# A change to a kernel

A Trainium2 kernel in raw Bass. Each change is traced through the code before it is run; then its result is given, and at the end why.

## The inputs

From the reference program:

~~~python
D_MODEL = 1024
BATCH = 1
SEQ = 512
DEPTH = 1
D_RNN = 1280
RNN_BLOCKS = 10
RNN_BW = D_RNN // RNN_BLOCKS
CONV_W = 4
LRU_C = 8.0
N_HEADS = 8
HEAD_DIM = 128
D_ATT = N_HEADS * HEAD_DIM
KV_RANK = 256
IDX_HEADS = 8
IDX_DIM = 64
TOPK_MAX = 256
Q_BLOCK = 128
IDX_SCALE = IDX_DIM ** -0.5 * IDX_HEADS ** -0.5
ATT_SCALE = HEAD_DIM ** -0.5
N_GROUPS = 4
EXP_PER_GROUP = 8
N_EXPERTS = N_GROUPS * EXP_PER_GROUP
TOP_K_INNER = 2
D_EXPERT = 512
MOE_BLOCK = 128
N_BRANCH = 2
EPS = 1e-6
SPLITS = (D_RNN, D_RNN, D_ATT, KV_RANK, IDX_HEADS * IDX_DIM, IDX_DIM, IDX_HEADS, N_BRANCH * D_MODEL)
D_IN = sum(SPLITS)
DEPTH_2 = 2
GRID_W = 64
NA_HEADS = 8
NA_HEAD_DIM = 64
NA_WIDTH = NA_HEADS * NA_HEAD_DIM
NA_WIN_ROWS = 8
NA_WIN_COLS = 16
NA_COL_BLOCK = NA_WIN_COLS
NA_KEY_COL_BLOCK = 2 * NA_WIN_COLS
DIFF_HEADS = 4
DIFF_HEAD_DIM = 64
DIFF_QK_WIDTH = DIFF_HEADS * 2 * DIFF_HEAD_DIM
DIFF_V_WIDTH = DIFF_HEADS * 2 * DIFF_HEAD_DIM
MLA_HEADS = 8
MLA_NOPE_DIM = 64
MLA_V_DIM = 64
def setup_inputs(seed=0):
    out = dict(first_inputs(seed))
    for name, value in second_inputs(seed + 1).items():
        if name != "x":
            out[name + "_2"] = value
    return out
def setup_inputs(seed=0):
    import zlib
    import numpy as np
    out = dict(_drawn_inputs(seed))
    spreads = {}
    factors = {'b_mod': 3.206,
     'norm1_g': 5.235,
     'conv_b': 6.79,
     'b_rg_a': 8.0,
     'b_rg_x': 8.0,
     'kv_norm_g': 8.0,
     'norm2_g': 7.306,
     'b_group': 7.373,
     'b_expert': 8.0,
     'final_g': 5.48,
     'b_gate_2': 8.0,
     'na_rpb_2': 8.0,
     'diff_lambda_2': 6.224,
     'diff_subln_g_2': 8.0,
     'mla_q_norm_g_2': 8.0,
     'mla_kv_norm_g_2': 8.0,
     'w_mla_qb_2': 5.013,
     'w_mla_kvb_2': 2.988}
    for name, (base, spread) in spreads.items():
        noise = np.random.default_rng([zlib.crc32(name.encode()), seed]).standard_normal(out[name].shape)
        drawn = base * np.exp(spread * noise) if base else spread * noise
        out[name] = __import__('jax').numpy.asarray(drawn.astype(out[name].dtype))
    for name, factor in factors.items():
        out[name] = (out[name] * factor).astype(out[name].dtype)
    return out
~~~

## The kernel

This version passes the check below. Parts that the changes do not touch are left out, as marked.

~~~python
from contextlib import ExitStack
import math
import numpy as np
import concourse.bass as bass
from concourse import mybir
P = 128
SEQ = 512
D = 1024
DC = D // P
NQB = SEQ // P
D_RNN = 1280
RC = D_RNN // P
CONV_W = 4
LRU_C = 8.0
HEADS = 8
KV_RANK = 256
KVC = KV_RANK // P
IDX_HEADS = 8
IDX_DIM = 64
IDX_SCALE = IDX_DIM ** -0.5 * IDX_HEADS ** -0.5
# ... lines 21 to 26 left out
EPS = 1e-6
# ... lines 28 to 46 left out
NA_KEYS = [(0, 2), (0, 3), (1, 4), (2, 4)]
# ... lines 48 to 112 left out
class Bank:
    def __init__(self, ps, banks, full, free):
        self.ps, self.banks, self.full, self.free = ps, banks, full, free
        self.made, self.took = 0, 0
    def claim(self, pe):
        if self.made >= 2:
            pe.wait_ge(self.free, self.made - 1)
        b = self.banks[self.made % 2]
        self.made += 1
        return self.ps[:, b, :]
    def take(self, eng):
        b = self.banks[self.took % 2]
        self.took += 1
        eng.wait_ge(self.full, self.took)
        return self.ps[:, b, :]
def build(nc, xT, crow, wmod, wrest, wfirst, wlayers, consts, vectors, brow, frow, lamv, rpb, w13, w2, out):
# ... lines 129 to 132 left out
    unsplit = [("rg", "ckv"), ("uk", "att_out")]
# ... lines 134 to 137 left out
    order = {slot: q for q, slot in enumerate(split)}
    def split_no(slot):
        return order.get(slot)
    with ExitStack() as ctx:
# ... lines 142 to 156 left out
        def V(name):
            a, b = vcol[name]
            return vec[:, a:b]
        ident, ones = K("ident"), K("ones")
# ... lines 161 to 170 left out
        a1, a2, s_abs, s_z, s_zz, hsp, hbx = sm(8), sm(8), sm(RC), sm(RC), sm(RC), sm(RC), sm(RC)
        wi_s = sm(NQB * IDX_HEADS)
# ... lines 173 to 179 left out
        s_int = sm(RC).bitcast(I32)
# ... lines 181 to 183 left out
        xr = at("xr", 96, [P, RC, SEQ + CONV_W])
        rnn = at("rnn", 117, [P, RC, SEQ])
        lru_a = at("lru_a", 137, [P, RC, SEQ])
        lru_t = at("lru_t", 157, [P, 2, 3, SEQ])
        qi = at("qi", 169, [P, 4, SEQ])
        ki = at("ki", 177, [P, SEQ])
        ckv = at("ckv", 179, [P, KVC, SEQ])
        sqb = at("sqb", 183, [P, 2, SEQ])
# ... lines 192 to 198 left out
        mixT = at("mixT", 137, [P, DC, SEQ])
        gb = at("gb", 153, [P, DC, SEQ])
        PT = at("PT", 169, [P, NQB, SEQ])
# ... lines 202 to 208 stand in the diff
        big = at("big", 152, [P, MOE_EXTRA * EXPERTS])
        tixI = at("tixI", 157, [P, 2 * NQB], I32)
        destI = at("destI", 157.125, [P, 2 * NQB], I32)
# ... lines 212 to 247 left out
        ml_gate = [sg[:, 0, :], sg[:, 1, :], sg3[:], P2[:, 3, :], sqb[:, 0, :], sqb[:, 1, :], acc[:], K("dist")[:, 0:SEQ]]
        cq = at("cq", 137, [P, MQC, SEQ])
        ckv2 = at("ckv2", 143, [P, KVC, SEQ])
# ... lines 251 to 269 left out
        ps = ctx.enter_context(nc.psum_tensor("ps", [P, 8, SEQ], F32))
# ... lines 271 to 275 left out
        A = Bank(ps, (0, 1), sem("a_full"), sem("a_free"))
        B = Bank(ps, (2, 3), sem("b_full"), sem("b_free"))
# ... lines 278 to 287 left out
        ckv_rdy = sem("ckv_rdy")
        mix2_rdy = sem("mix2_rdy")
        ix_score, ix_rel, ix_acc = (sem(n) for n in ("ix_score", "ix_rel", "ix_acc"))
# ... lines 291 to 340 left out
        def said(ins):
            if plan["owed"]:
                ins.then_inc(w_used, 1)
                plan["owed"] -= 1
# ... lines 345 to 353 left out
        def tile3(pe, bank, c0, hi, lo, nk, m=P, wait=None):
            for k in range(nk):
                wh, wl = chunk(pe, c0 + k)
# ... lines 357 to 362 left out
        def squares_pe(pe, n):
            cnt["sq_p"] += n
            pe.wait_ge(sq_added, cnt["sq_p"])
            b = B.claim(pe)
            for s in range(NQB):
                ins = pe.matmul(b[:, s:s + 1], acc[:, s * P:(s + 1) * P], ones[:, 0:1], start=True, stop=True)
            ins.then_inc(B.full, 1)
        def spread_pe(pe):
            cnt["nv_p"] += 1
            pe.wait_ge(inv_rdy, cnt["nv_p"])
            b = B.claim(pe)
            for s in range(NQB):
                ins = pe.matmul(b[:, s * P:(s + 1) * P], n_inv[:, s:s + 1].broadcast_to((P, P)), ident, start=True, stop=True)
            ins.then_inc(B.full, 1)
        def norm_pe(pe, n):
            squares_pe(pe, n)
            spread_pe(pe)
        def squares(act, X, n, wait=None):
            for c in range(n):
# ... lines 382 to 386 left out
                act.activation(sqb[:, k % 2, :], X[:, c, :], ACT.Square).then_inc(squared, 1)
                cnt["sq_a"] += 1
        def weights_hi(act, c, ahead=2):
# ... lines 390 to 392 left out
            while cnt["hi"] < min(upto, len(split)) and split[cnt["hi"]] < min(slot + SLOTS - 1, end):
# ... lines 394 to 397 left out
                act.activation(w_hi[:, q % HI_SLOTS, :], wring[:, home(g), :], ACT.Copy).then_inc(hi_rdy, 1)
# ... lines 399 to 431 left out
        def root(act):
            cnt["nv_a"] += 1
            act.wait_ge(norm_var, cnt["nv_a"])
            act.activation(n_inv, n_rec, ACT.Sqrt).then_inc(norm_rstd, 1)
# ... lines 436 to 448 left out
        def inverse_root(dve, width, eps):
            b = B.take(dve)
            dve.tensor_scalar(n_var, b[:, 0:NQB], 1.0 / width, eps, ALU.mult, ALU.add).then_inc(B.free, 1)
            dve.wait_ge(B.free, B.took)
            root_of_var(dve)
# ... lines 454 to 462 left out
        def spread(dve):
            dve.tensor_copy(rstd, B.take(dve)).then_inc(B.free, 1)
            dve.wait_ge(B.free, B.took)
        def inverse_var(dve, width, eps):
            inverse_root(dve, width, eps)
            spread(dve)
        rstd = acc[:]
# ... lines 470 to 492 left out
        def norm_in_step(dve, where, to, g, b):
# ... lines 494 to 513 left out
            for m in range(3):
                STT(out=hT[:, m, :], in0=hT[:, m, :], scalar=DN_ALPHA, in1=B.take(dve), op0=ALU.mult, op1=ALU.add).then_inc(B.free, 1)
# ... lines 516 to 530 left out
            for m in range(3, DC):
                square_in(m - 1)
                TT(hT[:, m, :], B.take(dve), hT[:, m, :], ALU.add).then_inc(dev_rdy, 1)
# ... lines 534 to 552 left out
            for c in range(DC):
# ... lines 554 to 556 left out
                y = hT[:, c, :] if to is None else x_lo_f[to][:, c, :]
                STT(out=y, in0=hT[:, c, :], scalar=g[:, c:c + 1], in1=ps[:, 7, :], op0=ALU.mult, op1=ALU.mult).then_inc(t_rdy, 1)
            cnt["t_d"] += DC
        def scale_split(dve, X, to, g, b, rdy, scale=None):
            scale = rstd if scale is None else scale
            def low(c):
                t = x_lo_f[to][:, c, :]
                dve.wait_ge(y_hi_rdy, cnt["t_d"] + c + 1)
                dve.scalar_tensor_tensor(out=x_lo[to][:, c, :], in0=t, scalar=b[:, c:c + 1], in1=x_hi[:, c, :].bitcast(F32),
                                         op0=ALU.add, op1=ALU.subtract).then_inc(rdy, 1)
            for c in range(DC):
                y = x_lo_f[to][:, c, :]
                dve.scalar_tensor_tensor(out=y, in0=X[:, c, :], scalar=g[:, c:c + 1], in1=scale, op0=ALU.mult, op1=ALU.mult).then_inc(t_rdy, 1)
# ... lines 570 to 574 left out
        names = {"lg": 144, "gmax": 4, "w": 32, "wm": 4, "goh": 16, "gd": 16, "ge": 16, "es": 32, "m1": 4, "m2": 4,
                 "oh1": 32, "oh2": 32, "d": 4, "ex": 4, "gw": 4, "p1": 4, "M1": 128, "M2": 128, "M": 128, "pos": 128,
                 "run": 128, "q0": 8, "cts": 32, "nb": 32, "cum": 32, "st": 32, "bq": 256, "be": MOE_EXTRA, "pos8": K2, "e8": K2, "st8": K2,
                 "q8": K2, "c8": K2, "blk8": K2, "half8": K2, "slot8": K2, "qI": 32}
# ... lines 579 to 585 stand in the diff
                t, u = divmod(i - start, units)
                if not 0 <= t < tiles:
                    return
                if u == 0:
                    state["bank"] = A.claim(pe)
                n = DC // units
                for k in range(u * n, (u + 1) * n):
                    wh, wl = chunk(pe, c0 + t * DC + k)
                    said(pe.matmul(state["bank"], wh, x[0][:, k, :], start=(k == 0), stop=False))
                    pe.matmul(state["bank"], wh, x[1][:, k, :], start=False, stop=False)
                    ins = pe.matmul(state["bank"], wl, x[0][:, k, :], start=False, stop=(k == DC - 1))
                if u == units - 1:
                    ins.then_inc(A.full, 1)
            return fill
        def units_pe(pe, units, ready, Pb=Pb, fill=None):
            U = len(units)
            for i in range(U + 3):
                if i < U:
                    u = units[i]
                    k = cnt["pv"] + i
                    ready(i)
                    if k >= 2:
                        pe.wait_ge(exp_done, k - 1)
                    ins = pe.matmul(ps[:, 4 + k % 2, 0:u["nk"] * P], u["q"], u["k"], start=True, stop=True)
                    ins.then_inc(sc_rdy, 1)
                if fill is not None:
                    fill(i)
                if 2 <= i < U + 2:
                    u = units[i - 2]
                    k = cnt["pv"] + i - 2
                    if u["summed"]:
                        pe.wait_ge(exp_done, k + 1)
                    else:
                        cnt["scaled"] += 1
                        pe.wait_ge(p_norm, cnt["scaled"])
                    if k >= 2:
                        pe.wait_ge(pt_rdy, k - 1)
                    for j in range(u["nk"]):
                        ins = pe.transpose(ps[:, 6 + k % 2, j * P:(j + 1) * P], Pb[:, k % 3, j * P:(j + 1) * P], ident)
                    ins.then_inc(turned, 1)
                if i >= 3 and "sum" in units[i - 3]:
                    pe.wait_ge(pt_rdy, cnt["pv"] + i - 2)
                    units[i - 3]["sum"](pe)
            cnt["pv"] += U
        def units_dve(dve, units, Pb=Pb, Lb=Lb, between=None):
# ... lines 631 to 638 left out
            def divide(h, q):
                r, n = 64 * (h % 2), slice(q * P, (q + 1) * P)
                if q == 0:
                    at_work["b"] = B.take(dve)
                b, to = at_work["b"], o2[r:r + 64, h // 2, n]
                after(dve, dve.reciprocal(to, b[64 - r:P - r, n]), dve_step, "dstep")
                ins = dve.tensor_tensor(to, b[r:r + 64, n], to, ALU.mult)
# ... lines 646 to 648 left out
            for i, u in enumerate(units):
# ... lines 650 to 654 left out
                if "bias" in u:
# ... lines 656 to 658 left out
                    after(dve, dve.scalar_tensor_tensor(out=Lb[:, k % 2, 0:n], in0=s, scalar=u["scale"], in1=b,
                                                        op0=ALU.mult, op1=ALU.add), dve_step, "dstep")
                    dve.reduce_max(m, Lb[:, k % 2, 0:n], AX_X, negate=True).then_inc(mx_rdy, 1)
                else:
                    after(dve, dve.reduce_max(m, s, AX_X, negate=True), dve_step, "dstep")
                    dve.tensor_scalar(m, m, u["scale"], None, ALU.mult).then_inc(mx_rdy, 1)
# ... lines 665 to 671 left out
            if units[0]["summed"]:
                for q in range(U - 7, U - 4):
                    divide(q // 4, q % 4)
                dve.tensor_copy(o2[64:P, 3, :], B.take(dve)[64:P, :]).then_inc(B.free, 1)
                dve.wait_ge(B.free, B.took)
            cnt["dv2"] += U
        def units_act(act, units, sums, Pb=Pb, PTs=(PT,), Lb=Lb, gates=None, between=None, pv_before=None):
# ... lines 679 to 687 left out
            for i in range(U + 3):
                if i < U:
# ... lines 690 to 696 left out
                    if u["summed"]:
                        act.activation(Pb[:, k % 3, 0:n], src, ACT.Exp, bias=negmax[:, k % 4:k % 4 + 1], scale=sc).then_inc(exp_done, 1)
# ... lines 699 to 703 left out
                if 2 <= i < U + 2:
# ... lines 705 to 708 left out
                    act.activation(PTs[u["h"] % len(PTs)][:, 0:u["nk"], u["qb"] * P:(u["qb"] + 1) * P], t, ACT.Copy).then_inc(pt_rdy, 1)
# ... lines 710 to 715 left out
        def na_units():
            units, i0 = [], 0
            for h in range(HEADS):
# ... lines 719 to 725 left out
                def total(pe, h=h, r=r):
                    b = B.claim(pe)
                    x, width = PT2s[h % 2], max(hi - lo for lo, hi in NA_KEYS)
# ... lines 729 to 761 left out
        dsa = []
# ... lines 763 to 785 left out
        def layer_pe(pe, l):
# ... lines 787 to 791 left out
            def values(c0, wait=None):
                for group in ((0, 1), (2,), (3,)):
                    b = {j: A.claim(pe) for j in group}
                    for k in range(DC):
                        c = c0 + 4 * k
                        if k < DC // 2 or group[-1] == NQB - 1:
                            wh, wl = chunk(pe, c, 4)
                        else:
                            if group[0] == 0 and k == DC // 2:
                                pe.wait_ge(lo_rdy, split_no(c // CHUNKS) + 1)
                            wh, wl = views(c, 4)
                        if group[0] == 0 and wait is not None:
                            wait(k)
                        for j in group:
                            xh, xl = (x[:, k, j * P:(j + 1) * P] for x in xa)
# ... lines 807 to 815 left out
            units_pe(pe, na_units(), lambda i: pe.wait_ge(A.free, A.made) if i == 0 else None, P2, woven(pe, base["na_g"], xa, DC, 3, 4))
# ... lines 817 to 828 left out
            pe.wait_ge(B.free, B.made)
            pe.wait_ge(roped, l * 16 + 8)
            U = len(pairs)
            fill = woven(pe, base["df_g"], xa, DC, 1, 2)
# ... lines 833 to 878 left out
            pe.wait_ge(lat_rdy, (l + 1) * (MQC + KVC))
            for h in range(HEADS):
                tile(pe, A.claim(pe)[0:MLA_QK, :], base["qb"] + h * MQC, cq, MQC, MLA_QK).then_inc(A.full, 1)
# ... lines 882 to 884 left out
            for h in range(0, HEADS, 2):
                tile(pe, A.claim(pe), base["kvb_k"] + (h // 2) * KVC, ckv2, KVC).then_inc(A.full, 1)
# ... lines 887 to 896 left out
            units_pe(pe, mla_units(), lambda i: pe.wait_ge(A.free, A.made) if i == 0 else None, P2,
# ... lines 898 to 907 left out
            for k in range(DC):
                pe.wait_ge(x_rdy, 2 * DC * l + DC + k + 1)
                for n, b in enumerate(first):
                    wh, wl = chunk(pe, base["ffn_in"] + 2 * k + n)
# ... lines 912 to 925 left out
        def layer_act(act, l):
            def copy(to, n=P):
                act.activation(to, A.take(act)[0:n, :], ACT.Copy).then_inc(A.free, 1)
            base = {name: end1 + l * size2 + c for name, c in two.items()}
            def gate(to, branch, m):
                act.activation(to, A.take(act), ACT.Tanh, scale=0.5, bias=half_b[l][:, branch * DC + m:branch * DC + m + 1]).then_inc(A.free, 1)
# ... lines 932 to 964 left out
            for i in range(U + 3):
# ... lines 966 to 974 left out
                if 2 <= i < U + 2:
# ... lines 976 to 978 left out
                    act.activation(PT2s[h % 2][:, :, qb * P:(qb + 1) * P], ps[:, 6 + k % 2, :].rearrange("p (j q) -> p j q", q=P),
                                   ACT.Copy).then_inc(pair_pt, 1)
# ... lines 981 to 1017 left out
            for h in range(0, HEADS, 2):
                b = A.take(act)
                act.activation(k96[0:64, h, :], b[0:64, :], ACT.Copy)
                act.activation(k96[0:64, h + 1, :], b[64:P, :], ACT.Copy).then_inc(A.free, 1)
# ... lines 1022 to 1026 left out
            for m in range(DC):
                act.wait_ge(branches_in, l * DC + m + 1)
                act.activation(m_hi[:, m, :], uT[:, m, :], ACT.Copy, scale=0.5).then_inc(m_hi_rdy, 1)
# ... lines 1030 to 1033 left out
            for m in range(FFC):
                weights_hi(act, base["ffn_in"] + 2 * m * DC)
                act.activation(g_f[:, m, :], A.take(act), ACT.Silu).then_inc(A.free, 1)
# ... lines 1037 to 1039 left out
            else:
                for c in range(DC):
                    act.wait_ge(t_rdy, cnt["t_a"] + c + 1)
                    act.activation(hT[:, c, :], hT[:, c, :], ACT.Identity, bias=V(f"ln2_b{l}")[:, c:c + 1]).then_inc(out_rdy, 1)
        def layer_dve(dve, l):
            step = lambda ins: after(dve, ins, dve_step, "dstep")
            TT, TS, STT = dve.tensor_tensor, dve.tensor_scalar, dve.scalar_tensor_tensor
            def merge(n, m):
                k = (3 * l + n) * DC + m
                g = (uT[:, m, :], df_gate[:, m, :], ml_gate[m])[n]
                STT(out=g, in0=g, scalar=1.0, in1=B.take(dve), op0=ALU.add, op1=ALU.mult).then_inc(B.free, 1)
# ... lines 1051 to 1068 left out
            def rope(x, to, cos, sin, n=P):
                step(TT(to, x, cos, ALU.mult))
                TT(x, B.take(dve)[0:n, :] if n != 32 else B.take(dve)[64:MLA_QK, :], sin, ALU.mult).then_inc(B.free, 1)
                dve.wait_ge(B.free, B.took)
                return TT(to, to, x, ALU.add)
            a = A2 + l * A_LAYER
# ... lines 1075 to 1105 left out
            for h in range(4):
# ... lines 1107 to 1109 left out
                inverse_var(dve, P, EPS)
                STT(out=o2[:, h, :], in0=o2[:, h, :], scalar=subg[:, l:l + 1], in1=rstd, op0=ALU.mult, op1=ALU.mult).then_inc(o_rdy, 1)
            dve.wait_ge(A.free, a)
            a += MQC + KVC + 1 + EARLY
            dve.wait_ge(o_rdy, 4 * (l + 1))
            heads_split()
            for n, parts in enumerate(MIXED):
                for kind, m in parts:
                    if kind == "o":
                        merge(1, m)
                if n in (1, 3):
                    sum_squares(dve, (MQC, KVC)[n // 2])
                    inverse_root(dve, (MQ_RANK, KV_RANK)[n // 2], EPS)
                elif n in (2, 4):
                    X, c_n, g = ((cq, MQC, V(f"mq_g{l}")), (ckv2, KVC, V(f"mkv_g{l}")))[n // 4]
                    spread(dve)
                    for c in range(c_n):
                        STT(out=X[:, c, :], in0=X[:, c, :], scalar=g[:, c:c + 1], in1=rstd, op0=ALU.mult, op1=ALU.mult).then_inc(lat_rdy, 1)
            x = krT[64:MLA_QK, :]
            t = raw[64:MLA_QK, 0, :]
            TT(t, B.take(dve)[64:MLA_QK, :], K("sin_m")[64:MLA_QK, :], ALU.mult).then_inc(B.free, 1)
# ... lines 1131 to 1146 left out
            norm_in_step(dve, 0, 1, V(f"ln1_g{l}"), V(f"ln1_b{l}"))
            for m in range(FFC):
                dve.wait_ge(A.free, a + m + 1)
                TT(g_f[:, m, :], B.take(dve), g_f[:, m, :], ALU.mult).then_inc(B.free, 1)
                dve.wait_ge(B.free, B.took)
                step(dve.tensor_copy(g_hi[:, m, :], g_f[:, m, :]))
                TT(g_lo[:, m, :], g_f[:, m, :], g_hi[:, m, :].bitcast(F32), ALU.subtract).then_inc(hid_rdy, 1)
            a += FFC
            assert a == A2 + (l + 1) * A_LAYER, (a, A2, A_LAYER)
            norm_in_step(dve, 1, 0 if l < LAYERS - 1 else None, V(f"ln2_g{l}"), V(f"ln2_b{l}"))
        A2 = RC + 2 * RC + KVC + 4 + 1 + 1 + RC + 2 * DC + HEADS + HEADS + 2 * NQB + HEADS + 1 + 2 * NQB
        A_LAYER = 4 + 8 + DC + 4 + 8 + 4 + DC + MQC + KVC + 1 + HEADS + HEADS // 2 + NQB + DC + FFC
        B2 = 2 + DC + 2 + DC + DC + 1 + 1 + 1
        B_MLA = HEADS + DC + 8 + 2 * 4 + DC + 2 * 2 + 1 + HEADS
        B_LAYER = B_MLA + HEADS + DC + DC + FFC + DC
        cnt["rp"] = 0
        block = ctx.enter_context(nc.Block())
        @block.sync
        def _(sp):
# ... lines 1166 to 1172 left out
            for s in range(n_slots1):
# ... lines 1174 to 1181 left out
                if 0 <= n < MOD_SLOTS:
                    for m in range(n, n + 2):
                        if n == 0:
                            sp.wait_ge(h_rdy, RC)
# ... lines 1186 to 1194 left out
            def part2(p, a, src):
                for j in range(2):
                    if not (isinstance(p, int) and p == 0):
                        sp.wait_ge(used2[a], 2 * p + j - 1)
                    elif 6 * a + 4 + j == router:
                        sp.wait_ge(A.free, A_ROWS + 1)
# ... lines 1201 to 1235 left out
        def _(pool):
# ... lines 1237 to 1245 left out
            def gather(p, rows):
                if p >= 1:
                    pool.wait_ge(xt_full, p)
                pool.indirect_dma_start(xs[:], None, u_rows, bass.IndirectOffsetOnAxis(ap=rows, axis=0)).then_inc(xs_in, 16)
# ... lines 1250 to 1283 left out
            for l in range(LAYERS):
# ... lines 1285 to 1289 left out
                def near_bias(h):
# ... lines 1291 to 1298 left out
                    for n, (lo, hi) in enumerate(NA_KEYS):
# ... lines 1300 to 1306 left out
                def norm_lo(to):
                    for c in range(DC):
                        cnt["lo_p"] = cnt.get("lo_p", DC * 2) + 1
                        pool.wait_ge(y_hi_rdy, cnt["lo_p"])
                        pool.tensor_tensor(x_lo[to][:, c, :], x_lo_f[to][:, c, :], x_hi[:, c, :].bitcast(F32), ALU.subtract).then_inc(x_rdy, 1)
# ... lines 1312 to 1328 left out
        def _(act):
# ... lines 1330 to 1332 left out
            act.activation(s_abs, V("lam"), ACT.Abs).then_inc(sp_rdy, 1)
# ... lines 1334 to 1336 left out
            root(act)
            norm_hi(act, (mod, 1))
            for n in range(RC):
                weights_hi(act, one["xr"] + n * DC)
                b = A.take(act)
                act.activation(xr[:, n, CONV_W - 1:CONV_W - 1 + SEQ], b, ACT.Copy)
                if n >= 2:
                    act.wait_ge(conv_rdy, n - 1)
                act.activation(ps[:, 4 + n % 2, :], b, ACT.Identity, scale=V("conv_w")[:, (CONV_W - 1) * RC + n:(CONV_W - 1) * RC + n + 1],
                               bias=V("conv_b")[:, n:n + 1]).then_inc(A.free, 1)
            def decay(n):
                act.wait_ge(gate_s, n + 1)
                act.activation(xr[:, n, 0:SEQ], lru_a[:, n, :], ACT.Tanh, scale=0.5).then_inc(gate_t, 1)
            for n in range(RC):
# ... lines 1351 to 1353 left out
                act.activation(lru_t[:, n % 2, 0, :], A.take(act), ACT.Sigmoid, bias=V("b_rg_a")[:, n:n + 1]).then_inc(A.free, 1)
                act.activation(lru_t[:, n % 2, 1, :], A.take(act), ACT.Tanh, scale=0.5, bias=hbx[:, n:n + 1]).then_inc(A.free, 1)
                if n >= 1:
                    decay(n - 1)
            decay(RC - 1)
            act.wait_ge(gate_t, RC)
            for n in range(RC):
                act.activation(lru_a[:, n, :], lru_a[:, n, :], ACT.Exp, scale=-1.0).then_inc(decay_rdy, 1)
            def square_root(n):
                act.wait_ge(gated_x, RC)
                if n >= 2:
                    act.wait_ge(h_rdy, n - 1)
                act.activation(ps[:, 2 + n % 2, :], xr[:, n, 0:SEQ], ACT.Copy)
                r = ps[:, 4 + n % 2, :]
                act.activation(r, xr[:, n, 0:SEQ], ACT.Sqrt).then_inc(lru_sqrt, 1)
                act.wait_ge(lru_sqrt, n + 1)
                act.activation(ps[:, 6 + n % 2, :], r, ACT.Square).then_inc(root_sq, 1)
            def gelu(n):
                weights_hi(act, one["gr"] + n * DC)
# ... lines 1373 to 1387 stand in the diff
            act.wait_ge(A.free, A.took)
            for n in range(RC):
# ... lines 1390 to 1410 stand in the diff
                act.activation(qT[:, h, :], A.take(act), ACT.Copy).then_inc(A.free, 1)
            for h in range(HEADS):
                act.activation(kT[:, h, :], A.take(act), ACT.Copy).then_inc(A.free, 1)
            for s in range(NQB):
                for n in range(2):
                    act.activation(vS[:, s, n * SEQ:(n + 1) * SEQ], A.take(act), ACT.Copy).then_inc(A.free, 1)
            def att_out(u):
                b = A.take(act)
                act.activation(a_hi[:, u["h"], :], b, ACT.Copy)
                act.activation(qT[:, u["h"], :], b, ACT.Copy).then_inc(A.free, 1)
            units_act(act, dsa, att_out, Lb=Lb1,
# ... lines 1422 to 1425 left out
            for c in range(DC):
                squares(act, hT[:, c:c + 1, :], 1, lambda _: act.wait_ge(h1_rdy, c + 1))
                act.activation(uT[:, c, :], hT[:, c, :], ACT.Copy, scale=a2[:, c:c + 1]).then_inc(u_rdy, 1)
            root(act)
            logits = A.take(act)
            act.activation(logT[0:GROUPS + EXPERTS, :], logits[0:GROUPS + EXPERTS, :], ACT.Copy)
            act.activation(logT[64:64 + GROUPS + EXPERTS, :], logits[64:64 + GROUPS + EXPERTS, :], ACT.Copy).then_inc(A.free, 1)
            act.wait_ge(inv_rdy, cnt["nv_a"])
            for r in range(NQB):
                for n in range(2):
                    act.activation(u_tok[:, r, n * SEQ:(n + 1) * SEQ], A.take(act), ACT.Copy, scale=n_inv[:, r:r + 1]).then_inc(A.free, 1)
                act.wait_ge(A.free, A_ROWS + 1 + 2 * r + 2)
# ... lines 1438 to 1484 left out
            root(act)
            act.wait_ge(v_scale, 1)
            act.activation(y_tok[:, 0, 0, :], y_tok[:, 0, 0, :], ACT.Identity, scale=n_inv[:, 0:1], bias=v_off[:, 0:1]).then_inc(v_rdy, 1)
            for c in range(DC):
                act.wait_ge(v_turned, c + 1)
                for to in (x_hi, x_lo_f[0]):
                    ins = act.activation(to[:, c, :], ps[:, c, :], ACT.Identity, scale=V("ln_in_g")[:, c:c + 1], bias=V("ln_in_b")[:, c:c + 1])
# ... lines 1492 to 1498 left out
        def _(dve):
# ... lines 1500 to 1512 left out
            step(dve.tensor_tensor(mod[:, 0:16], mod[:, 0:16], V("b_mod")[:, 0:16], ALU.add))
            dve.scalar_tensor_tensor(out=a1, in0=mod[:, 8:16], scalar=1.0, in1=V("norm1_g"), op0=ALU.add, op1=ALU.mult).then_inc(a_coef, 1)
            dve.wait_ge(a_coef, 1)
            inverse_var(dve, D, EPS)
            scale_split(dve, hT, 1, a1, mod, u_rdy)
            dve.tensor_scalar(hbx, V("b_rg_x"), 0.5, None, ALU.mult)
            after(dve, dve.tensor_scalar(hsp, V("lam"), -1.0, 0.0, ALU.mult, ALU.max), dve_step, "dstep")
# ... lines 1520 to 1541 left out
            cw = V("conv_w")
            dve.wait_ge(pad_rdy, 1)
            for n in range(RC):
                dve.wait_ge(A.free, n + 1)
                for w in range(CONV_W - 1):
                    taps = ps[:, 4 + n % 2, :]
                    ins = dve.scalar_tensor_tensor(out=taps if w < CONV_W - 2 else rnn[:, n, :], in0=xr[:, n, w:w + SEQ],
                                                   scalar=cw[:, w * RC + n:w * RC + n + 1], in1=taps, op0=ALU.mult, op1=ALU.add)
# ... lines 1550 to 1552 left out
            for n in range(RC):
                t = lru_t[:, n % 2]
                dve.wait_ge(A.free, RC + 2 * n + 2)
# ... lines 1556 to 1558 left out
            dve.wait_ge(gated_x, RC)
            a_free_gr = RC + 2 * RC + KVC + 4 + 1 + 1
            def gated_h(n):
                dve.wait_ge(A.free, a_free_gr + n + 1)
# ... lines 1563 to 1580 left out
                dve.tensor_tensor_scan(x, a, r, 0.0, ALU.mult, ALU.add).then_inc(h_rdy, 1)
            behind = {5: (0,), 6: (1, 2), 7: (3, 4), 8: (5, 6), 9: (7, 8, 9)}
            for n in range(RC):
                recur(n)
# ... lines 1585 to 1594 stand in the diff
                o, n = qb * (qb + 1) // 2, (qb + 1) * P
                w = sel[:, o:o + qb + 1, :].rearrange("p j q -> p (j q)")
# ... lines 1597 to 1605 stand in the diff
            for n in range(MOD_SLOTS):
                dve.wait_ge(rest_mod_in[n % 2], 16 * (n // 2 + 1))
# ... lines 1608 to 1613 stand in the diff
            step(dve.tensor_tensor(mod[:, 16:48], mod[:, 16:48], V("b_mod")[:, 16:48], ALU.add))
            dve.scalar_tensor_tensor(out=a2, in0=mod[:, 32:40], scalar=1.0, in1=V("norm2_g"), op0=ALU.add, op1=ALU.mult).then_inc(a_coef, 1)
            dve.wait_ge(rest_in, 16)
            c0 = K("causal")
# ... lines 1618 to 1631 left out
                ins = dve.tensor_scalar(works[qb], works[qb], TAKEN, -1.0, ALU.is_equal, ALU.add)
            after(dve, ins, dve_step, "dstep")
            for qb in range(1, NQB):
# ... lines 1635 to 1641 stand in the diff
            dve.wait_ge(B.free, B.took)
            dve.wait_ge(A.free, A_ATT)
            for h in range(HEADS):
                dve.tensor_tensor(a_lo[:, h, :], qT[:, h, :], a_hi[:, h, :].bitcast(F32), ALU.subtract).then_inc(a_lo_rdy, 1)
            for m in range(DC):
                dve.tensor_tensor(gb[:, m, :], B.take(dve), gb[:, m, :], ALU.mult).then_inc(B.free, 1)
# ... lines 1648 to 1651 left out
            for m in range(DC):
                if m == 0:
                    dve.wait_ge(x_back, 16)
                dve.scalar_tensor_tensor(out=hT[:, m, :], in0=B.take(dve), scalar=mod[:, 16 + m:17 + m], in1=xS[:, m, :],
# ... lines 1656 to 1659 left out
                if m == DC - 2:
                    dve.memset(hid[MOE_ROWS:P, :, :], 0.0)
                    dve.memset(logT[32:64, :], 0.0)
                    after(dve, dve.tensor_tensor(both[:], ident[:, 0:GROUPS + EXPERTS], ident[:, 64:64 + GROUPS + EXPERTS], ALU.add), dve_step, "dstep")
# ... lines 1664 to 1666 left out
            inverse_root(dve, D, EPS)
# ... lines 1668 to 1672 left out
            b = B.take(dve)
# ... lines 1674 to 1708 left out
            def whole(to, x, by, n):
                q = T("qI").bitcast(I32)[:, 0:n]
                step(TS(q, x, 1.0 / by, None, ALU.mult))
                step(dve.tensor_copy(to, q))
                step(STT(out=T("w")[:, 0:n], in0=to, scalar=float(by), in1=x, op0=ALU.mult, op1=ALU.is_gt))
                step(TT(to, to, T("w")[:, 0:n], ALU.subtract))
# ... lines 1715 to 1717 left out
            def chosen(to, by):
                step(TT(T("bq").rearrange("p (c e) -> p c e", e=EXPERTS), m3, by.unsqueeze(1).broadcast_to((P, K2, EXPERTS)), ALU.mult))
                step(dve.reduce_sum(T(to), T("bq").rearrange("p (c e) -> p c e", e=EXPERTS), AX_X))
            chosen("e8", K("block")[:, 0:EXPERTS])
            step(TS(T("e8"), T("e8"), float(MOE_ROWS), None, ALU.mult))
            b = B.take(dve)
# ... lines 1724 to 1848 left out
            step(TS(n_rec, h_sq, LN_EPS / D, LN_EPS * EPS, ALU.mult, ALU.add))
# ... lines 1850 to 1867 left out
            for l in range(LAYERS):
# ... lines 1869 to 1871 left out
                step(TS(subg[:, l:l + 1], V(f"subln{l}"), 1.0 - init, None, ALU.mult))
                step(TS(half_b[l], V(f"b_gate{l}"), 0.5, None, ALU.mult))
# ... lines 1874 to 1876 left out
        def _(pe):
            pe.wait_ge(const_in, 16)
            norm_pe(pe, DC)
            u = x_hi, x_lo[1]
            for n in range(RC):
                tile3(pe, A.claim(pe), one["xr"] + n * DC, *u, DC, wait=(lambda k: pe.wait_ge(u_rdy, k + 1)) if n == 0 else None).then_inc(A.full, 1)
            for n in range(RC):
                pe.wait_ge(conv_rdy, n + 1)
                for g in range(2):
                    b = A.claim(pe)
                    w = chunk(pe, one["rg"] + 2 * n + g)
                    said(pe.matmul(b[:, 0:SEQ // 2], w, rnn[:, n, 0:SEQ // 2], start=True, stop=True))
                    pe.matmul(b[:, SEQ // 2:], w, rnn[:, n, SEQ // 2:], start=True, stop=True).then_inc(A.full, 1)
            for m in range(KVC):
                tile3(pe, A.claim(pe), one["ckv"] + m * DC, *u, DC).then_inc(A.full, 1)
            for m in range(4):
                tile3(pe, A.claim(pe), one["qi"] + m * DC, *u, DC).then_inc(A.full, 1)
# ... lines 1894 to 1918 stand in the diff
            pe.wait_ge(ckv_rdy, KVC)
            for m in range(HEADS):
                tile(pe, A.claim(pe), one["uk"] + m * KVC, ckv, KVC).then_inc(A.full, 1)
            for s in range(NQB):
                for n in range(2):
                    b = A.claim(pe)
                    for k in range(KVC):
                        w = chunk(pe, one["uv"] + (2 * k + n) * 4, 4)
                        ins = pe.matmul(b, ckv[:, k, s * P:(s + 1) * P], w, start=(k == 0), stop=(k == KVC - 1))
                        if k < KVC - 1:
                            said(ins)
                    ins.then_inc(A.full, 1)
            pe.wait_ge(gh_rdy, RC)
            rnn_bank = {}
            def rnn_out(i):
                m, u = divmod(i, 4)
                if m < DC:
                    if u == 0:
                        rnn_bank[m] = B.claim(pe)
                    for k in range((0, 3, 6, 8)[u], (3, 6, 8, RC)[u]):
                        ins = pe.matmul(rnn_bank[m], chunk(pe, one["rnn_out"] + m * RC + k), rnn[:, k, :], start=(k == 0), stop=(k == RC - 1))
                        if k < RC - 1:
# ... lines 1941 to 1947 stand in the diff
            for m in range(DC):
                tile3(pe, B.claim(pe), one["out"] + m * DC, mix_hi, mix_lo, DC,
                      wait=(lambda k: pe.wait_ge(mix2_rdy, k + 1)) if m == 0 else None).then_inc(B.full, 1)
            assert A.made == A_ROWS
# ... lines 1952 to 1955 left out
            for k in range(DC):
                said(pe.matmul(ps[0:N, 7, 0:1], w[:, k * N:(k + 1) * N], mod[:, 24 + k:25 + k], start=(k == 0), stop=False))
            pe.matmul(ps[0:N, 7, 0:1], browS, ones[0:1, 0:1], start=False, stop=True).then_inc(shift_sum, 1)
            b = A.claim(pe)
            for k in range(DC):
                if k == DC - 2:
                    squares_pe(pe, DC)
# ... lines 1963 to 1966 left out
            def rows_turned(r, n):
                b = A.claim(pe)
                for c in range(4):
                    ins = pe.transpose(b[:, c * P:(c + 1) * P], uT[:, 4 * n + c, r * P:(r + 1) * P], ident)
                ins.then_inc(A.full, 1)
            rows_turned(0, 0)
            pe.wait_ge(A.free, A_ROWS + 1)
# ... lines 1974 to 1977 left out
            pe.matmul(b[:, NQB * N:(NQB + 1) * N], shift_e[0:N, :].broadcast_to((N, P)), ident[0:N, 0:N], start=True, stop=True).then_inc(B.full, 1)
# ... lines 1979 to 1991 left out
            pe.wait_ge(A.free, A.made)
            pe.wait_ge(B.free, B.made)
            def turn_x(p):
                pe.wait_ge(xs_in, 16 * p + 16)
                for c in range(DC):
                    ins = pe.transpose(ps[:, c // 4, (c % 4) * P:(c % 4 + 1) * P], xs[:, c * P:(c + 1) * P], ident)
# ... lines 1998 to 2008 left out
            def down(p, a):
                pe.wait_ge(hid_done, 2 * p + a + 1)
                for c in range(4):
                    ins = pe.transpose(ps[:, 4, c * P:(c + 1) * P], hid[:, a, c * P:(c + 1) * P], ident)
# ... lines 2013 to 2025 left out
            def h1_rows_turned(i):
                pe.wait_ge(h1_kept, i + 1)
                r, n = divmod(i, 2)
                for c in range(4):
                    ins = pe.transpose(ps[:, 7, c * P:(c + 1) * P], hT[:, 4 * n + c, r * P:(r + 1) * P], ident)
# ... lines 2031 to 2095 left out
def _wide(w, width=P):
# ... lines 2097 to 2150 left out
def _arrays(i):
# ... lines 2152 to 2155 left out
    parts = {n: _chunks(part[n]) for n in ("xr", "gr", "q", "ckv", "qi", "mg")}
# ... lines 2157 to 2172 left out
    for l in range(LAYERS):
# ... lines 2174 to 2176 left out
        parts = {n: _chunks(part[n]) for n in ("na_qk", "df_qk", "cq", "mckv")}
# ... lines 2178 to 2188 left out
        qb = i["w_mla_qb_2"][l].reshape(MQ_RANK, HEADS, MLA_QK)
# ... lines 2190 to 2243 left out
~~~

## The check

Each version is built for the chip and then run in the instruction-level simulator with its race detector on. The run must end, and the outputs must be finite and agree with the reference within bounds. A version can fail by a data race, a semaphore race, a deadlock, NaN or inf, wrong values, a read of memory that it has not written, or a refusal by the build. The simulator fills memory that was never written with NaN and refuses most reads of bytes that still belong to an earlier tile. The race detector takes semaphore waits and drains, with what follows from them, as order. Queue order serves between TensorE's matmuls and transposes, except in the row-tile case below; on another engine it does not order a compute instruction's write after an earlier compute instruction's read, whatever the distance. It also counts as data races, when nothing orders them, two engines on one PSUM bank and 32-partition quadrant, reads included; two matmuls from different row tiles of one tiling mode into one bank and quadrant; and two Pool instructions in which different Q7 cores both read or both write the same 16 partitions, the cores being counted from each operand's start partition. A wait on an engine's compute instruction covers its earlier compute instructions. Most reads of SBUF or PSUM bytes last written under another tensor's name are refused, padding included.

## Change 1, to the kernel above

~~~diff
--- before.py
+++ after.py
@@ -202,7 +202,9 @@
         Bb = at("Bb", 177, [P, SEQ])
         Pb = at("Pb", 183, [P, 3, SEQ])
         vS = at("vS", 16, [P, NQB, HEADS * P])
-        rel = sqb
+        def rel(k):
+            return ps[:, 4 + k % 4, 0:(k // IDX_HEADS + 1) * P]
+        wi_rows = sqb[:, 1, :]
         mring = at("mring", 32, [P, 12, 2 * D])
         u_tok = at("u_tok", 128, [P, NQB, D])
         gt = at("gt", 144, [P, 2048])
@@ -579,7 +581,7 @@
         starts = dict(zip(names, np.cumsum([0] + list(names.values())).tolist()))
         def T(name):
             return gt[:, starts[name]:starts[name] + names[name]]
-        A_ATT = A_ROWS = RC + 2 * RC + KVC + 4 + 1 + 1 + RC + 2 * DC + HEADS + HEADS + 2 * NQB + HEADS
+        A_ATT = A_ROWS = RC + 2 * RC + KVC + 4 + 1 + 1 + RC + 1 + 2 * DC + HEADS + HEADS + 2 * NQB + HEADS
         def woven(pe, c0, x, tiles, start, units):
             state = {}
             def fill(i):
@@ -1373,15 +1375,15 @@
                 if n >= 2:
                     act.wait_ge(gh_rdy, n - 1)
                 act.activation(lru_t[:, n % 2, 2, :], A.take(act), ACT.Gelu_apprx_tanh).then_inc(A.free, 1)
-            parts = [(ckv[:, c, :], SEQ, 1.0) for c in range(KVC)] + [(qi[:, m, :], SEQ, 1.0) for m in range(4)]
-            parts += [(ki[:], SEQ, 1.0), (wi_s, NQB * IDX_HEADS, IDX_SCALE)]
+            parts = [(ckv[:, c, :], P, 1.0) for c in range(KVC)] + [(qi[:, m, :], P, 1.0) for m in range(4)]
+            parts += [(ki[:], P, 1.0), (wi_rows[0:IDX_HEADS, :], IDX_HEADS, IDX_SCALE)]
             roots = {1: (2,), 2: (3,), 3: (4,), 5: (5,), 7: (6,)}
-            for n, (to, width, scale) in enumerate(parts):
+            for n, (to, rows, scale) in enumerate(parts):
                 if n == 0:
                     square_root(0)
                     square_root(1)
                 weights_hi(act, one["ckv"] + n * DC)
-                act.activation(to, A.take(act)[:, 0:width], ACT.Copy, scale=scale).then_inc(A.free, 1)
+                act.activation(to, A.take(act)[0:rows, :], ACT.Copy, scale=scale).then_inc(A.free, 1)
                 if n >= 1:
                     for m in roots.get(n, ()):
                         square_root(m)
@@ -1390,21 +1392,19 @@
                 gelu(n)
                 if n in (1, 3, 4):
                     square_root(7 + (1, 3, 4).index(n))
+            act.activation(wi_s, A.take(act)[:, 0:NQB * IDX_HEADS], ACT.Copy).then_inc(A.free, 1)
             squares(act, ckv, KVC)
-            root(act)
             act.wait_ge(gh_rdy, RC)
             for m in range(2 * DC):
                 weights_hi(act, one[f"mg{m // 2}"] + (m % 2) * DC)
                 to = mixT if m < DC else gb
                 act.activation(to[:, m % DC, :], A.take(act), ACT.Sigmoid).then_inc(A.free, 1)
-                if m == 0:
-                    act.wait_ge(ckv_rdy, KVC)
                 for k in range(2 * m, 2 * m + 2):
                     act.wait_ge(ix_score, k + 1)
-                    if k >= 2:
-                        act.wait_ge(ix_acc, k - 1)
-                    n = (k // IDX_HEADS + 1) * P
-                    act.activation(rel[:, k % 2, 0:n], ps[:, 4 + k % 2, 0:n], ACT.Relu).then_inc(ix_rel, 1)
+                    r = rel(k)
+                    act.activation(r, r, ACT.Relu).then_inc(ix_rel, 1)
+                if m == 0:
+                    root(act)
             act.wait_ge(mod_used, 1 + MOD_SLOTS)
             for h in range(HEADS):
                 weights_hi(act, one["q"] + h * DC)
@@ -1585,10 +1585,6 @@
                 for m in behind.get(n, ()):
                     gated_h(m)
             sum_squares(dve, KVC)
-            inverse_var(dve, KV_RANK, EPS)
-            for c in range(KVC):
-                dve.scalar_tensor_tensor(out=ckv[:, c, :], in0=ckv[:, c, :], scalar=V("kv_g")[:, c:c + 1], in1=rstd,
-                                         op0=ALU.mult, op1=ALU.mult).then_inc(ckv_rdy, 1)
             dve.wait_ge(table_clear, 16)
             def score_in(k):
                 qb, h = divmod(k, IDX_HEADS)
@@ -1597,9 +1593,9 @@
                 wt = wi_s[:, k:k + 1]
                 dve.wait_ge(ix_rel, k + 1)
                 if h == 0:
-                    ins = dve.tensor_scalar(w, rel[:, k % 2, 0:n], wt, None, ALU.mult)
+                    ins = dve.tensor_scalar(w, rel(k), wt, None, ALU.mult)
                 else:
-                    ins = dve.scalar_tensor_tensor(out=w, in0=rel[:, k % 2, 0:n], scalar=wt, in1=w, op0=ALU.mult, op1=ALU.add)
+                    ins = dve.scalar_tensor_tensor(out=w, in0=rel(k), scalar=wt, in1=w, op0=ALU.mult, op1=ALU.add)
                 ins.then_inc(ix_acc, 1)
                 dve.wait_ge(ix_acc, k + 1)
             assert MOD_SLOTS == 2 * DC and NQB * IDX_HEADS == 2 * MOD_SLOTS
@@ -1608,6 +1604,13 @@
                 for h in range(2):
                     ins = mod_tile(mods[:, n % 2, h * D:(h + 1) * D], MOD_FIRST + 2 * n + h)
                 ins.then_inc(mod_used, 1)
+                if n == 0:
+                    inverse_root(dve, KV_RANK, EPS)
+                if n == 1:
+                    spread(dve)
+                    for c in range(KVC):
+                        dve.scalar_tensor_tensor(out=ckv[:, c, :], in0=ckv[:, c, :], scalar=V("kv_g")[:, c:c + 1], in1=rstd,
+                                                 op0=ALU.mult, op1=ALU.mult).then_inc(ckv_rdy, 1)
                 score_in(2 * n)
                 score_in(2 * n + 1)
             dve.wait_ge(mod_used, 1 + MOD_SLOTS)
@@ -1635,7 +1638,7 @@
                 ins = dve.tensor_scalar(works[qb], works[qb], -MASKED, None, ALU.mult)
             after(dve, ins, dve_step, "dstep")
             def rnn_gate(m):
-                dve.wait_ge(A.free, a_free_gr + RC + m + 1)
+                dve.wait_ge(A.free, a_free_gr + RC + 1 + m + 1)
                 dve.tensor_tensor(mixT[:, m, :], B.take(dve), mixT[:, m, :], ALU.mult).then_inc(B.free, 1)
             units_dve(dve, dsa, Lb=Lb1, between=lambda i: rnn_gate(i // 4 - 1) if i >= 5 and i % 4 == 1 else None)
             rnn_gate(DC - 1)
@@ -1894,25 +1897,30 @@
             tile3(pe, A.claim(pe), one["ki"], *u, DC).then_inc(A.full, 1)
             b = A.claim(pe)
             w = chunk(pe, one["wi"])
-            for s in range(NQB):
-                o = b[:, s * IDX_HEADS:(s + 1) * IDX_HEADS]
-                for k in range(DC):
-                    (xh, xl), (wh, wl) = (x[:, k, s * P:(s + 1) * P] for x in u), (x[:, k * IDX_HEADS:(k + 1) * IDX_HEADS] for x in w)
-                    said(pe.matmul(o, xh, wh, start=(k == 0), stop=False))
-                    pe.matmul(o, xh, wl, start=False, stop=False)
-                    ins = pe.matmul(o, xl, wh, start=False, stop=(k == DC - 1))
+            for k in range(DC):
+                wh, wl = (x[:, k * IDX_HEADS:(k + 1) * IDX_HEADS] for x in w)
+                said(pe.matmul(b[0:IDX_HEADS, :], wh, u[0][:, k, :], start=(k == 0), stop=False))
+                pe.matmul(b[0:IDX_HEADS, :], wh, u[1][:, k, :], start=False, stop=False)
+                ins = pe.matmul(b[0:IDX_HEADS, :], wl, u[0][:, k, :], start=False, stop=(k == DC - 1))
             ins.then_inc(A.full, 1)
             for m in range(RC):
                 tile3(pe, A.claim(pe), one["gr"] + m * DC, *u, DC).then_inc(A.full, 1)
-            norm_pe(pe, KVC)
+            b = A.claim(pe)
+            for s in range(NQB):
+                ins = pe.transpose(b[:, s * IDX_HEADS:(s + 1) * IDX_HEADS], wi_rows[0:IDX_HEADS, s * P:(s + 1) * P], ident[0:IDX_HEADS, 0:IDX_HEADS])
+            ins.then_inc(A.full, 1)
             for m in range(2 * DC):
                 tile3(pe, A.claim(pe), one[f"mg{m // 2}"] + (m % 2) * DC, *u, DC).then_inc(A.full, 1)
+                if m == 0:
+                    squares_pe(pe, KVC)
+                if m == 1:
+                    spread_pe(pe)
                 for k in range(2 * m, 2 * m + 2):
                     qb, h = divmod(k, IDX_HEADS)
                     r = 64 * (h % 2)
-                    if k >= 2:
-                        pe.wait_ge(ix_rel, k - 1)
-                    pe.matmul(ps[:, 4 + k % 2, 0:(qb + 1) * P], qi[r:r + 64, h // 2, qb * P:(qb + 1) * P],
+                    if k >= 4:
+                        pe.wait_ge(ix_acc, k - 3)
+                    pe.matmul(ps[:, 4 + k % 4, 0:(qb + 1) * P], qi[r:r + 64, h // 2, qb * P:(qb + 1) * P],
                               ki[r:r + 64, 0:(qb + 1) * P], start=True, stop=True).then_inc(ix_score, 1)
             for m in range(HEADS):
                 tile3(pe, A.claim(pe), one["q"] + m * DC, *u, DC).then_inc(A.full, 1)
@@ -1941,7 +1949,7 @@
                             said(ins)
                     if u == 3:
                         ins.then_inc(B.full, 1)
-            units_pe(pe, dsa, lambda i: (pe.wait_ge(ix_rel, NQB * IDX_HEADS), pe.wait_ge(A.free, A.made)) if i == 0 else None, fill=rnn_out)
+            units_pe(pe, dsa, lambda i: (pe.wait_ge(ix_acc, NQB * IDX_HEADS), pe.wait_ge(A.free, A.made)) if i == 0 else None, fill=rnn_out)
             for m in range(DC):
                 tile3(pe, B.claim(pe), one["att_out"] + m * DC, a_hi, a_lo, DC,
                       wait=(lambda k: pe.wait_ge(a_lo_rdy, k + 1)) if m == 0 else None).then_inc(B.full, 1)
~~~

### Trace

1. The diff, hunk by hunk.
 - `rel` turns from an alias of `sqb` into `ps[:, 4 + k % 4, 0:n]`, and `wi_rows` names `sqb[:, 1, :]`.
 - `A_ATT = A_ROWS` gains `+ 1`.
 - The ACT `parts` are cut by rows, so wi lands in `wi_rows[0:8, :]`.
 - ACT takes one more A bank into `wi_s`. The wait on `ckv_rdy` goes, Relu works in place in PSUM, and `root` moves after m = 0.
 - The DVE `inverse_var` and ckv scaling move into n = 0 and n = 1 of the mod loop.
 - `score_in` reads `rel(k)`.
 - `rnn_gate` counts one more `A.free`.
 - PE computes wi transposed, turns it back through a new A bank, splits `norm_pe` over m = 0 and 1, and cycles scores over four banks on `ix_acc`.
 - The dsa units wait on `ix_acc` instead of `ix_rel`.

2. wi on PE. The output is `b[0:IDX_HEADS, :]`, 8 partitions by 512 fp32, which is one bank. The stationary operand is [128, 8] and the moving one [128, 512]. The group starts at k = 0 and stops at k = 7 in a single group over that bank, so no second `first_mm` clears it. The calls of `said` fall from 32 to 8; each pays one owed increment, and what is owed is set in left-out lines.

3. Does the transpose read `wi_rows` before ACT writes it? The claims before wi number 10 + 20 + 2 + 4 + 1 = 37, so wi is A tile 38, and gr takes 39 to 48. At the transpose's claim `made` is 48, so PE waits for `A.free` >= 47. ACT's release of tile 38 is the copy that writes `wi_rows`, and it is covered. The eight rows and all 512 columns were written under `sqb`. Each transpose is [8, 128] to [128, 8] with `ident[0:8, 0:8]`, filling columns 0 to 31, exactly what `wi_s` copies.

4. Does `squares(act, ckv, KVC)` overwrite `sqb[:, 1, :]` while PE still transposes it? ACT issues `act.activation(wi_s, A.take(act)...` first, and that take waits for `A.full` = 49, raised by the last transpose. Closed. The reverse, `wi_rows` over the norm's squares, follows the xr tiles, which needed `u_rdy` from DVE after its sums.

5. Scores, first trips. At m = 0 PE runs the mg tile, then `squares_pe`, which waits on `sq_added`. That comes from DVE `sum_squares(dve, KVC)`, issued after every `recur` and `gated_h`. Banks 2 to 7, used by `square_root` and the scans, are therefore finished with before k = 0 to 3 write banks 4 to 7, and before B claims banks 2 and 3.
 At k = 4 PE waits for `ix_acc` >= 1, which is score 0 consumed from bank 4. At k = 17 it waits for 14, so score 13 is consumed from the same bank 5. At k = 31 it waits for 28, so score 27 is consumed from bank 7. ACT's in-place Relu sits between `ix_score` k + 1 and `ix_rel` k + 1, and DVE reads after the latter. The PSUM page of the Trainium skill forbids two engines on one bank and quadrant; each bank here passes from PE to ACT to DVE to PE by semaphores. DVE has one PSUM tensor input in `scalar_tensor_tensor`, `w` being `sel`, which is legal.

6. Is there a cycle through the moved norm? DVE at n = 0 needs `B.full` from `squares_pe`, which needs `sq_added` and, in `B.claim`, `B.free` >= 1, met since the first norm. ACT reaches `root` after Relu 0 and 1, which need scores 0 and 1, and these need no `ix_acc`. PE at m = 1 waits in `spread_pe` for `inv_rdy`, which follows DVE's n = 0 and ACT's root. DVE at n = 1 takes that bank. ACT's m = 1 Sigmoid needs only the mg tile that precedes `spread_pe`. No cycle appears. Whether `mod_tile` uses `acc` as scratch stands in left-out lines.

7. The removed wait on `ckv_rdy`. It guarded `rel` as `sqb` bytes; nothing now writes `sqb` there. `mixT` and `gb` are still written behind `gh_rdy` RC. PE keeps its own wait on `ckv_rdy` before uk.

8. The A counts, stage one. There is one more claim on PE and one more take on ACT, both between gr and mg, so the orders agree. `a_free_gr` = 38 stays right for gr. The `rnn_gate` wait 38 + 10 + 1 + m + 1 names the release of mg tile m. `assert A.made == A_ROWS` sees the new `+ 1` and holds.

9. The A counts, stage two. Does every other constant built from this sum move? The printed line is `A2 = RC + 2 * RC + KVC + 4 + 1 + 1 + RC + 2 * DC + HEADS + HEADS + 2 * NQB + HEADS + 1 + 2 * NQB`, the same sum written out plus the logits and eight row tiles. No hunk touches it. The old `A_ROWS` was 48 + 16 + 8 + 8 + 8 + 8 = 96, and `A2` = 96 + 1 + 8 = 105. Now `A_ROWS` is 97, and after logits and rows 106 tiles have been made. `A2` remains 105, one short.

10. Does the short base matter? `layer_dve` sets `a = A2 + l * A_LAYER` and uses it as an absolute `A.free` target: `dve.wait_ge(A.free, a)`, and for the feed-forward `dve.wait_ge(A.free, a + m + 1)` before `TT(g_f[:, m, :], B.take(dve), g_f[:, m, :], ALU.mult)`. With the base one short, the target is met by the release before the intended one. For m = 0 it is met by the A tile preceding the feed-forward; for m = 5 by the Silu of m = 4.

11. Does anything else order DVE's read of `g_f[:, m, :]` after ACT's Silu of m? `B.take` waits for `B.full`, raised by PE on the up tile. PE's claim of the next A tile requires releases only two tiles back, so it does not imply Silu m. `act.activation(g_f[:, m, :], A.take(act), ACT.Silu).then_inc(A.free, 1)` carries only `A.free`. DVE may read and overwrite `g_f[:, m, :]` while ACT writes it.

12. Does an assertion stop the build first? The printed `assert a == A2 + (l + 1) * A_LAYER` is relative to `A2`, so the stale base satisfies it. No printed line compares `A.made` with `A2`. A lower threshold cannot hang anything.

13. Weighing. The index-score rework closes on every printed line. The stale `A2` leaves the second stage's DVE waits one release short, and the accesses to `g_f` by ACT and DVE then have no order. The race detector should report this whatever values result. The forecast is a data race, with a hidden count assertion as the lesser possibility.

Verdict before the run: it fails with a data race (chance of passing: 5 in 100).

### Result

The version failed with a data race.

~~~text
RaceCondition: Single-core race (core 0)
READ(uT_50) without proper synchronization with prior op WRITE(uT_50) which is Activation instruction #570, but this READ is only synchronized with Activation instructions through #569.
Prior Instruction I-3078 : ACT Activation wait:S[a_full]>=126 out=[dt.float32@uT_50_set+3584:[[4096, 128], [1, 512]]] in=[dt.float32@ps_set+512:[[4096, 128], [1, 512]], dt.float32@small_56_set+269:[[448, 128], [1, 1]], 0.5, 0] func=ActivationFunctionType.Tanh  update:S[a_free]++1
Current Instruction I-7063 : DVE TensorScalarPtr wait:S[b_full]>=47 out=[dt.float32@uT_50_set+3584:[[4096, 128], [1, 512]]] in=[dt.float32@uT_50_set+3584:[[4096, 128], [1, 512]], 1, dt.float32@ps_set+1024:[[4096, 128], [1, 512]]] op0=AluOpType.add reverse0=False op1=AluOpType.mult reverse1=False apply_transpose=False is_tensor_scalar_addr=False is_scalar_tensor_tensor=True is_tensor_tensor_scan=False negate_second_output=False  update:S[b_free]++1
~~~

## Trying a fix

Steps 9 and 10 found this: `A2` stays 105 where 106 tiles precede the layers. `a_full` >= 126 is 106 + 4 + 8 + DC, the last `uT` gate, offset 3584 = 7 * 512; DVE's `merge(0, 7)` at `b_full` >= 47 is covered only through 125. Derive `A2` from `A_ROWS`.

~~~diff
--- before.py
+++ after.py
@@ -1157,5 +1157,5 @@
             assert a == A2 + (l + 1) * A_LAYER, (a, A2, A_LAYER)
             norm_in_step(dve, 1, 0 if l < LAYERS - 1 else None, V(f"ln2_g{l}"), V(f"ln2_b{l}"))
-        A2 = RC + 2 * RC + KVC + 4 + 1 + 1 + RC + 2 * DC + HEADS + HEADS + 2 * NQB + HEADS + 1 + 2 * NQB
+        A2 = A_ROWS + 1 + 2 * NQB
         A_LAYER = 4 + 8 + DC + 4 + 8 + 4 + DC + MQC + KVC + 1 + HEADS + HEADS // 2 + NQB + DC + FFC
         B2 = 2 + DC + 2 + DC + DC + 1 + 1 + 1
~~~

`A2` becomes 97 + 1 + 8 = 106, so every wait built on `a` names the intended release, both the `uT` gates and the Silu of `g_f`. The releases exist, so the higher targets should not deadlock, and the relative assertion still holds. B's claims keep their number. The remaining risk is a left-out absolute A count, or a second fault behind this race; both look small. Chance of passing: 89 in 100.

The patched version passed the check.

The pass confirms `A2` = 106 and the unchanged B count for the simulator; the version was not run on a chip. The patch cures the fault and gives up nothing of the change. The message shows the read in `merge(0, 7)` ordered only through Activation #569, one before the write; the wait itself is left out, so its target of 125 is inferred, while the patched run, which changes `A2` alone, shows that the missing order hangs on `A2`; the forecast's "every wait built on `a`" rests partly on such lines too. No further place to mend shows in the printed code.

## Why change 1 failed

The deciding rule, from the check's message, is that a read must be synchronized with the write before it; a count wait one release short does not do that. Before the change the literal sum in `A2` equalled the tiles made, which protected these lines. The Trainium skill's architecture page says that engines run in parallel and that unsynced access to the same memory is a real hazard, so a chip could read stale gates; not run.

The trace in hindsight. The forecast of a data race was right. Step 9 decided it: its 96, 97, 105 and 106 all recount correctly. Steps 10, 11 and 13 name `g_f` as the meeting place, whereas the reported pair is earlier, on `uT`. The `g_f` pair shares the same short base, is likely also unordered, and was not run separately; the patched version restores the base for both. Step 2 says too much with "each pays one owed increment": `said` pays only `if plan["owed"]`, so a call may pay none. Step 2 on what `said` owes, step 5 on the earlier bank users and step 6 on `mod_tile` rested partly on left-out lines. The pass settles, for the simulator, the doubts about the score banks, the moved norm and a hidden count assertion; nothing about the chip.

To carry over. When a change adds a tile to a ring whose semaphore is awaited by absolute counts, recompute every constant that repeats that count, including one written out again for a later stage; an assertion relative to the stale constant does not catch it.
